# A change to a kernel

A Trainium2 kernel in raw Bass. Each change is traced through the code before it is run; then its result is given, and at the end why.

## The inputs

From the reference program:

~~~python
D_MODEL = 1024
BATCH = 1
SEQ = 256
DEPTH = 1
HEAD_DIM = 64
NSA_HEADS = 8
NSA_GROUPS = 2
NSA_REP = NSA_HEADS // NSA_GROUPS
CMP_BLOCK = 32
CMP_STRIDE = 16
CMP_HIDDEN = 256
SEL_BLOCK = 64
SEL_TOPK = 16
NSA_WINDOW = 512
NSA_QBLOCK = 128
SWA_HEADS = 8
SWA_KV_HEADS = 2
SWA_REP = SWA_HEADS // SWA_KV_HEADS
SWA_WINDOW = 128
SWA_QBLOCK = 128
D_FF = 4 * D_MODEL
NUM_BUCKETS = 32
MAX_DISTANCE = 1024
N_BIAS_HEADS = NSA_HEADS + SWA_HEADS
RMS_EPS = 1e-6
NSA_Q_DIM = NSA_HEADS * HEAD_DIM
NSA_KV_DIM = NSA_GROUPS * HEAD_DIM
SWA_Q_DIM = SWA_HEADS * HEAD_DIM
SWA_KV_DIM = SWA_KV_HEADS * HEAD_DIM
IN_SIZES = (NSA_Q_DIM,) + (NSA_KV_DIM,) * 6 + (3 * NSA_HEADS, SWA_Q_DIM, SWA_KV_DIM, SWA_KV_DIM, D_MODEL, D_MODEL)
IN_DIM = int(sum(IN_SIZES))
IN_OFFSETS = tuple(int(o) for o in np.cumsum(IN_SIZES)[:-1])
DEPTH_2 = 2
N_A_LAYERS = DEPTH_2 // 2
N_B_LAYERS = DEPTH_2 - N_A_LAYERS
POOL_WINDOWS = (2, 4, 8, 16)
N_POOL_GROUPS = len(POOL_WINDOWS)
HEAD_DIM_2 = 128
def setup_inputs(seed=0):
    out = dict(first_inputs(seed))
    for name, value in second_inputs(seed + 1).items():
        if name != "x":
            out[name + "_2"] = value
    return out
def setup_inputs(seed=0):
    import zlib
    import numpy as np
    out = dict(_drawn_inputs(seed))
    spreads = {}
    factors = {'attn_sinks': 6.858, 'kv_norm_2': 4.908, 'k_norm_2': 8.0, 'q_norm_2': 8.0}
    for name, (base, spread) in spreads.items():
        noise = np.random.default_rng([zlib.crc32(name.encode()), seed]).standard_normal(out[name].shape)
        drawn = base * np.exp(spread * noise) if base else spread * noise
        out[name] = jnp.asarray(drawn.astype(out[name].dtype))
    for name, factor in factors.items():
        out[name] = (out[name] * factor).astype(out[name].dtype)
    return out
~~~

## The kernel

This version passes the check below. Parts that the changes do not touch are left out, as marked.

~~~python
from contextlib import ExitStack
import math
import numpy as np
import concourse.bass as bass
from concourse import mybir
F32 = mybir.dt.float32
F32R = mybir.dt.float32r
ALU = mybir.AluOpType
ACT = mybir.ActivationFunctionType
AX = mybir.AxisListType
P = 128
T = 256
D = 1024
KT = D // P
# ... lines 15 to 19 left out
SLOT = 2048
# ... lines 21 to 23 left out
NMOD = 20
# ... lines 25 to 43 left out
MLP_ORDER = [("g", 0, 0), ("g", 0, 1)]
# ... lines 45 to 52 left out
    return sum(32 if m in TWO_LOADS else 16 for m in range(n % 3, n + 1, 3))
PAIR_MODS = [(0, 1), (2, 3), (4, 5), (6, 7), (18, 19), (8, 17), (9, 10), (11, 12), (13, 14), (15, 16)]
# ... lines 55 to 69 left out
PIECES = []
WINDOW = {}
# ... lines 72 to 103 stand in the diff
    if _where[0] in START:
        PIECES_AT[START[_where[0]] + _where[1]] = _r[0]
    else:
        WINDOW[_where] = _r
# ... lines 108 to 161 left out
def build(nc, A, cst_dram, onehot_dram, dmask_dram, band_dram, bias_dram, out):
    with ExitStack() as ctx:
        def sb(name, shape, dt=F32):
            return ctx.enter_context(nc.sbuf_tensor(name, shape, dt))
        def sem(name):
            return ctx.enter_context(nc.semaphore(name))
# ... lines 168 to 173 left out
        acc = sb("acc", [P, 3, SLOT])
        xt = sb("xt", [P, 2, D])
        full = sb("full", [P, KT, T])
        uhi = sb("uhi", [P, KT, T], F32R)
        ulo = sb("ulo", [P, KT, T], F32R)
# ... lines 179 to 184 left out
        vec = sb("vec", [P, 112])
        adab = sb("adab", [P, NMOD * KT])
        mods = sb("mods", [P, NMOD, KT])
        scal = sb("scal", [P, 8, KT])
        st = sb("st", [P, 2, 8])
        csilu = sb("csilu", [P, KT])
        eps = sb("eps", [P, 1])
# ... lines 192 to 197 left out
        bank = [ctx.enter_context(nc.psum_tensor(f"bank{i}", [P, 512], F32)) for i in range(8)]
        def const(name):
            return cst[:, CST[name][0]:CST[name][1]]
        ident, ones = const("ident"), const("ones")
        SA = {"ffn0": 0, "ffn1": 2, "kv": 3, "ffn2": 4, "moba": 5, "ffn3": 6}
# ... lines 203 to 236 left out
        mix_t = cols(mix, 0, 2, D)
        wide_t = cols(wide, 0, 2, D)
        def xs_of(e):
            return mix_t if e else wide_t
        act_g = cols(mix, 0, 2, 256)
        hf2 = cols(mix, 512, 2, 256)
        hf5 = cols(mix, 0, 2, 512)
        full2 = cols(mix, 0, KT, T)
# ... lines 245 to 272 left out
        f_root = sem("f_root")
# ... lines 274 to 276 left out
        lo_done = sem("lo_done")
        pe_done = sem("pe_done")
        ada_used = sem("ada_used")
        ada_sum = sem("ada_sum")
        mods_done = sem("mods_done")
# ... lines 282 to 288 left out
        x_ready = sem("x_ready")
# ... lines 290 to 295 stand in the diff
        u2_hi = sem("u2_hi")
# ... lines 297 to 360 left out
        act_own = sem("act_own")
# ... lines 362 to 377 left out
        def vrow(name):
            return slice(VEC[name], VEC[name] + 8)
# ... lines 380 to 418 left out
        def hidden_bank(name, i, t):
            return bank[t] if i == 0 else bank[4 + t]
        F_END = {1: START["mlp"], 2: START["ffn0"], 3: START["pool"], 4: START["ffn1"], 5: START["kv"],
                 6: START["wq"], 7: START["ffn3"], 8: N_SLOTS}
        F_ROW = {1: 1, 2: 2, 3: 0, 4: 1, 5: 2, 6: 1, 7: 2, 8: 0}
# ... lines 424 to 431 stand in the diff
            else:
                eng.wait_ge(f_ready, 3 * (v - 1) + 2 * t + c + 1)
        @block.sync
        def _(sp):
            def slot(n, view, src):
                if before(n):
                    sp.wait_ge(lo_done, before(n))
# ... lines 439 to 441 left out
            def job(j):
                pair, k = j // KT, j % KT
                rows = slice(k * P, k * P + P)
# ... lines 445 to 597 left out
        def _(pe):
# ... lines 599 to 604 left out
            def u_part(o, n, k, wk, t, start, stop):
                return mm3(o, uhi[:, k, tokens(t)], ulo[:, k, tokens(t)], v4(whi, n)[:, wk, :], v4(wlo, n)[:, wk, :],
                           start, stop)
            def partition_sum(r):
                pair, which, mod, half, at, col = PIECES[r]
                pe.wait_ge(ada_used, KT * (pair + 1))
# ... lines 611 to 617 stand in the diff
                else:
                    ins = nc.tensor.matmul(bank[at][:], ones, a[:, 512 * half:512 * half + 512], start=True, stop=True)
                ins.then_inc(ada_sum, 1)
            def piece(n):
                if n in PIECES_AT:
                    pe.wait_ge(mods_done, PIECES_AT[n])
# ... lines 624 to 667 stand in the diff
                pe.wait_ge(lo_done, n + 1)
# ... lines 669 to 671 left out
                ins.then_inc(pe_done, 1)
# ... lines 673 to 913 left out
            def first_values(i):
                pair = [(u, *units[u]) for u in (2 * i, 2 * i + 1)]
# ... lines 916 to 966 left out
            for q in range(4):
# ... lines 968 to 977 left out
                ins.then_inc(pe_done, 1)
# ... lines 979 to 981 left out
            b = START["mlp"]
            first_chunk(b, 1, [hidden_bank("mlp", 0, t) for t in range(2)])
            for i in range(1, MLP_N):
                o = [hidden_bank("mlp", i, t) for t in range(2)]
                if i == 1:
                    window_taken(1)
                if i > 1:
                    pe.wait_ge(h_full, 2 * i)
                u_slot(b + MLP_AT["g", i, 0], 0, o)
                turn_h(2 * i - 2, i - 1, hf5, 0)
# ... lines 992 to 1001 left out
            def ffn(name, e):
# ... lines 1003 to 1012 left out
                for i in range(1, FFN_N):
                    o = [hidden_bank(name, i, t) for t in range(2)]
                    if i > 1:
                        pe.wait_ge(h_full, 2 * (c0 + i))
                    elif name == "ffn2":
                        pe.wait_ge(k_done, 2)
                    if i == 1 and e in (2, 4):
                        window_taken(e)
                    u_slot(b + FFN_AT["g", i, 0], 0, o)
                    if i == 1 and name == "ffn2":
                        pe.wait_ge(k_done, 4)
                    turn_h(p0 + i - 1, c0 + i - 1, hf2, 0)
# ... lines 1025 to 1038 left out
            def windows(t, c):
                pe.wait_ge(pool_h, 2 * t + c + 1)
                for k in range(4):
                    kk = 4 * c + k
# ... lines 1043 to 1046 left out
                ins.then_inc(u_turned, 1)
            def windows_across():
                pe.wait_ge(x_ready, 12)
                for kk in range(KT):
                    nc.tensor.matmul(bank[2 + kk // 4][:, kk % 4 * P:kk % 4 * P + 16], wide_t[:, 0, kk * P:(kk + 1) * P],
# ... lines 1052 to 1058 stand in the diff
                                      ulo[:, 2 * g + k, tokens(t)], v8(whi, n)[:, 2 * g + k, :],
                                      v8(wlo, n)[:, 2 * g + k, :], k == 0, k == 1)
                    ins.then_inc(pe_done if t and c else f_ready, 1)
            n = START["pool"]
            pe.wait_ge(pool_in, 32)
# ... lines 1064 to 1076 stand in the diff
                for h in range(2):
# ... lines 1078 to 1080 left out
                ins.then_inc(done, 1)
            b = START["kv"]
            first_chunk(b, 5, bank[4:6])
# ... lines 1084 to 1090 stand in the diff
                turn_heads(p, k_t, bank[4 + p], k_turned)
# ... lines 1092 to 1146 left out
        def _(act):
            own = [0]
            def link(ins):
                own[0] += 1
                ins.then_inc(act_own, 1)
                act.wait_ge(act_own, own[0])
            def conv(n):
                if n >= N_SLOTS:
                    return
                act.wait_ge(loaded[ring(n)], filled(n))
                if before(n):
                    act.wait_ge(pe_done, before(n))
                if n in QUERY_SLOTS:
                    for g in range(2):
                        ins = nc.scalar.activation(paired(whi, n, g), grouped(raw, n, g), ACT.Copy)
                else:
                    ins = nc.scalar.activation(whi[:, ring(n), :], raw[:, ring(n), :], ACT.Copy)
                ins.then_inc(hi_done, 1)
            def conv_tiles(n):
                act.wait_ge(loaded[ring(n)], filled(n))
                for k in range(4):
                    nc.scalar.activation(paired_tile(whi, n, k), grouped_tile(raw, n, k),
                                         ACT.Copy).then_inc(hi_done if k == 3 else tile_hi, 1)
            LN_EXP, SILU, GELU = "natural_log_exp_and_others", "silu_and_others", "gelu_apprx_tanh_and_others"
            def cell(t, at):
# ... lines 1172 to 1223 stand in the diff
            act.wait_ge(eps_ready, 1)
# ... lines 1225 to 1228 left out
            nc.scalar.activation(st[:, :, 3], st[:, :, 3], ACT.Exp, scale=-0.5).then_inc(root0, 1)
            def first_high(c):
                for t in range(2):
                    act.wait_ge(u_full, 2 * c + t + 1)
# ... lines 1233 to 1355 left out
            def y_high(c):
                for q in (2 * c, 2 * c + 1):
                    act.wait_ge(y_turned, q + 1)
                    nc.scalar.activation(uhi[:, 2 * q:2 * q + 2, :], bank[4 + q][:], ACT.Copy).then_inc(y_hi, 1)
            act.wait_ge(pe_done, UP + 3)
# ... lines 1361 to 1363 left out
            act.wait_ge(pe_done, UP + 4)
            y_high(1)
# ... lines 1366 to 1372 stand in the diff
                    act.wait_ge(pe_done, PIECE_SLOT[p - 2] + 1)
                nc.scalar.activation(hb(p)[0], bank[6][:], ACT.Copy).then_inc(h_hi, 1)
# ... lines 1375 to 1381 stand in the diff
                if kind == "g" and i > 0:
# ... lines 1383 to 1387 left out
                if at > 0:
# ... lines 1389 to 1395 stand in the diff
                    if (kind, q) == ("g", 0) and i > 0:
                        h_high(p0 + i - 1)
                    if (kind, q) == ("g", 1):
                        act.wait_ge(pe_done, b + at + 1)
# ... lines 1400 to 1408 left out
            for t in range(2):
# ... lines 1410 to 1432 stand in the diff
                    s = slice(h * P, (h + 1) * P)
# ... lines 1434 to 1472 left out
            act.wait_ge(pe_done, b + 4)
# ... lines 1474 to 1479 left out
            act.wait_ge(pe_done, b + 6)
# ... lines 1481 to 1487 stand in the diff
                heads_copy(p, k2, bank[4 + p], k_turned, k_done)
            act.wait_ge(pe_done, b + 8)
            u2_high(1)
            conv(b + 10)
            nc.scalar.preload_act_table_set(SILU)
# ... lines 1493 to 1499 stand in the diff
            q_take(0, 4, [(t, bank[t][:]) for t in range(2)])
# ... lines 1501 to 1505 left out
            act.wait_ge(pe_done, b + 3)
# ... lines 1507 to 1544 left out
            act.wait_ge(s_pv, NU + 8)
# ... lines 1546 to 1552 stand in the diff
            own = [0]
            def link(ins):
                own[0] += 1
                ins.then_inc(dve_own, 1)
                dve.wait_ge(dve_own, own[0])
            def job(j):
                pair, k = j // KT, j % KT
# ... lines 1560 to 1569 left out
            def conv(n):
                if n >= N_SLOTS:
                    return
                dve.wait_ge(hi_done, n + 1)
                if n in QUERY_SLOTS:
                    for g in range(2):
                        ins = nc.vector.tensor_tensor(paired(wlo, n, g), grouped(raw, n, g),
                                                      paired(whi, n, g).bitcast(F32), ALU.subtract)
                else:
                    ins = nc.vector.tensor_tensor(wlo[:, ring(n), :], raw[:, ring(n), :],
                                                  whi[:, ring(n), :].bitcast(F32), ALU.subtract)
                ins.then_inc(lo_done, 1)
                for j in JOBS_AT.get(n, ()):
                    job(j)
            def conv_half(n, half):
                if half == 0:
                    dve.wait_ge(hi_done, n + 1)
                s = slice(SLOT // 2 * half, SLOT // 2 * (half + 1))
                ins = nc.vector.tensor_tensor(wlo[:, ring(n), s], raw[:, ring(n), s], whi[:, ring(n), s].bitcast(F32),
                                              ALU.subtract)
                if half:
                    ins.then_inc(lo_done, 1)
# ... lines 1592 to 1594 left out
            GAIN_OF = {1: ("ffn0", norm_g(0, 0)), 7: ("ffn1", norm_g(0, 2)),
# ... lines 1596 to 1598 left out
            def take_sums(pieces):
# ... lines 1600 to 1606 stand in the diff
                        dve.wait_ge(row_in[f"c{m}"], 16)
                        c = crow[ROW_OF[m]][:, 512 * half:512 * half + 512]
                        nc.vector.scalar_tensor_tensor(out=c, in0=bank[at][:], scalar=0.0 if m == 3 else 1.0, in1=c,
                                                       op0=ALU.add, op1=ALU.add).then_inc(mods_done, 1)
# ... lines 1611 to 1624 stand in the diff
            def take_window(v, parts=(0, 1)):
                take_sums([r for part in parts for r in WINDOW.get((v, part), ())])
            def add_x(v, t, c):
                s = slice(512 * c, 512 * c + 512)
                w = F_WEIGHT[v] if v in F_WEIGHT else st[:, t, 7:8]
                wait_f(dve, v, t, c)
# ... lines 1631 to 1676 stand in the diff
            dve.wait_ge(mix_pre_done, 1)
            dve.wait_ge(root0, 1)
            for c in range(2):
                for t in range(2):
                    s = slice(512 * c, 512 * c + 512)
                    nc.vector.tensor_scalar(wide_t[:, t, s], xt[:, t, s], st[:, t, 3:4], None, ALU.mult).then_inc(u0_ready, 1)
# ... lines 1683 to 1861 left out
            conv(b + 3)
# ... lines 1863 to 1869 stand in the diff
                dve.wait_ge(h_hi, p + 1)
                nc.vector.tensor_tensor(hb(p)[1], bank[6][:], hb(p)[0].bitcast(F32), ALU.subtract).then_inc(h_lo, 1)
            for at, (kind, i, q) in enumerate(MLP_ORDER[:-2]):
# ... lines 1873 to 1877 left out
                take_piece(b + at)
            b = START["ffn0"]
            dve.wait_ge(row_in["mlp_post"], 16)
            turn(2, b, scal[:, SA["ffn0"], :], mods[:, 0, :])
            take_window(2)
            conv(b + 2)
            def gains_on_angles(r):
                dve.wait_ge(rotary_in, 64 * (r + 1))
# ... lines 1886 to 1910 left out
            def pool_input(t):
                dve.wait_ge(pool_root, t + 1)
                for c in range(2):
                    s = slice(512 * c, 512 * c + 512)
                    link(nc.vector.scalar_tensor_tensor(out=wide_t[:, t, s], in0=xt[:, t, s], scalar=st[:, t, 3:4],
                                                        in1=crow[4][:, s], op0=ALU.mult, op1=ALU.mult))
# ... lines 1917 to 1923 stand in the diff
# ... lines 1924 to 1932 left out
# ... lines 1933 to 1944 stand in the diff
            b = START["kv"]
            turn(5, b, scal[:, SA["kv"], :], mods[:, 18, :])
# ... lines 1947 to 1954 stand in the diff
                link(nc.vector.tensor_tensor(dst, src, cos, ALU.mult))
# ... lines 1956 to 1992 left out
# ... lines 1993 to 1999 stand in the diff
                dve.wait_ge(q_taken, t + 1)
# ... lines 2001 to 2050 left out
def kernel(**inputs):
# ... lines 2052 to 2061 left out
    for name, a in tables.items():
        arrays[name] = a
        tabs.append(nc.dram_tensor(name, a.shape, F32, kind="ExternalInput").ap())
# ... lines 2065 to 2069 left out
~~~

## The check

Each version is built for the chip and then run in the instruction-level simulator with its race detector on. The run must end, and the outputs must be finite and agree with the reference within bounds. A version can fail by a data race, a semaphore race, a deadlock, NaN or inf, wrong values, a read of memory that it has not written, or a refusal by the build. The simulator fills memory that was never written with NaN and refuses most reads of bytes that still belong to an earlier tile.

## Change 1, to the kernel above

~~~diff
--- before.py
+++ after.py
@@ -72,32 +72,35 @@
 PIECES_AT = {}
 PAIR_SUMMED = {}
 def _piece(mod, half, b, col):
-    pair = next(p for p, mods in enumerate(PAIR_MODS) if mod in mods)
-    PIECES.append((pair, PAIR_MODS[pair].index(mod), mod, half, b, col))
+    first = mod[0] if half in ("sum", "turn") else mod
+    pair = next(p for p, mods in enumerate(PAIR_MODS) if first in mods)
+    PIECES.append((pair, PAIR_MODS[pair].index(first), mod, half, b, col))
     PAIR_SUMMED[pair] = len(PIECES)
-for _where, _pieces in (((1, 0), ((0, None, 7, 0), (1, None, 7, 8))),
+for _where, _pieces in (((1, 0), (((0, 1), "sum", 7, 0),)),
+                        (("mlp", 3), (((0, 1), "turn", 7, 0),)),
                         (("mlp", 10), ((2, 0, 7, 0),)),
                         (("mlp", 12), ((2, 1, 7, 0),)),
                         (("mlp", 14), ((3, 0, 7, 0),)),
                         (("mlp", 16), ((3, 1, 7, 0),)),
-                        ((2, 0), ((4, 0, 6, 0), (4, 1, 7, 0))),
-                        ((2, 1), ((5, 0, 4, 0), (5, 1, 5, 0))),
-                        (("ffn0", 3), ((6, None, 7, 0),)),
-                        (("ffn0", 5), ((7, None, 7, 0),)),
-                        ((3, 0), ((18, None, 7, 0),)),
-                        ((3, 1), ((19, None, 7, 8),)),
+                        ((2, 0), ((4, 0, 6, 0), (4, 1, 7, 0), (5, 0, 4, 0), (5, 1, 5, 0))),
+                        (("ffn0", 3), (((6, 7), "sum", 7, 0),)),
+                        (("ffn0", 5), (((6, 7), "turn", 7, 0),)),
+                        (("ffn0", 20), (((18, 19), "sum", 7, 0),)),
+                        (("ffn0", 22), (((18, 19), "turn", 7, 0),)),
                         ((4, 0), ((8, 0, 4, 0),)),
                         ((4, 1), ((8, 1, 5, 0),)),
                         (("ffn1", 3), ((17, 0, 7, 0),)),
                         (("ffn1", 5), ((17, 1, 7, 0),)),
-                        ((5, 0), ((9, None, 7, 0),)),
-                        ((5, 1), ((10, None, 7, 8),)),
-                        (("ffn2", 4), ((11, 0, 7, 0),)),
-                        (("ffn2", 6), ((11, 1, 7, 0),)),
-                        (("ffn2", 8), ((12, None, 7, 0),)),
-                        ((6, 0), ((13, None, 7, 0),)),
-                        ((6, 1), ((15, None, 6, 0), (14, 0, 4, 0), (14, 1, 5, 0))),
-                        (("wq", 2), ((16, None, 7, 0),))):
+                        (("ffn1", 20), (((9, 10), "sum", 7, 0),)),
+                        (("ffn1", 22), (((9, 10), "turn", 7, 0),)),
+                        ((5, 0), ((11, 0, 7, 0), (11, 1, 6, 0))),
+                        (("ffn2", 4), (((12,), "sum", 7, 0),)),
+                        (("ffn2", 6), (((12,), "turn", 7, 0),)),
+                        (("ffn2", 20), (((13,), "sum", 7, 0),)),
+                        (("ffn2", 22), (((13,), "turn", 7, 0),)),
+                        ((6, 0), ((14, 0, 4, 0), (14, 1, 5, 0))),
+                        ((6, 1), (((15, 16), "sum", 6, 0),)),
+                        (("wq", 2), (((15, 16), "turn", 7, 0),))):
     _r = range(len(PIECES), len(PIECES) + len(_pieces))
     for _args in _pieces:
         _piece(*_args)
@@ -290,6 +293,7 @@
         u0_ready = sem("u0_ready")
         u_turned = sem("u_turned")
         u_full = sem("u_full")
+        u_made = sem("u_made")
         u_hi = sem("u_hi")
         u_lo = sem("u_lo")
         u2_full = sem("u2_full")
@@ -424,8 +428,19 @@
         F_WEIGHT = {3: 0.5, 4: 1.0, 5: 0.5, 6: 0.5, 7: 1.0, 8: 0.5}
         def f_bank(v, t, c):
             return bank[(4 if v == 7 else 0) + 2 * t + c]
-        def turned(e):
-            return e - (e > 3)
+        TURNS = {0: 0, 1: 4, 2: 12, 3: 20, 4: 24, 5: 32, 6: 40, 7: 48}
+        SCALED = {2: 4, 4: 7, 5: 10, 6: 13, 7: 16}
+        MADE = {1: 0, 2: 4, 4: 8, 5: 12, 6: 16, 7: 20}
+        UNITS = [(t, 4 * c + 2 * h) for c in range(2) for t in range(2) for h in range(2)]
+        def unit_bank(e, i):
+            t, k = UNITS[i]
+            if e == 5:
+                return bank[k // 2][:, t * T:(t + 1) * T]
+            even0, even, odd = (4, 6, 5) if e == 1 else (0, 3, 2)
+            return bank[odd if i % 2 else even if i else even0][:, 0:T]
+        def unit_u(buf, i):
+            t, k = UNITS[i]
+            return buf[:, k:k + 2, t * P:(t + 1) * P]
         def wait_f(eng, v, t, c):
             if t == 1 and c == 1:
                 eng.wait_ge(pe_done, F_END[v])
@@ -611,7 +626,18 @@
                 if r == 0:
                     pe.wait_ge(cst_rest, 16)
                 a = acc[:, pair % 2, which * D:(which + 1) * D]
-                if half is None:
+                if half == "sum":
+                    for c in range(2 * len(mod)):
+                        ins = nc.tensor.matmul(bank[at][32 * c:32 * c + 32, :], ones[:, 0:32],
+                                               acc[:, pair % 2, which * D + 512 * c:which * D + 512 * c + 512], start=True,
+                                               stop=True, skip_group_check=True)
+                elif half == "turn":
+                    pe.wait_ge(mods_done, r)
+                    n = 64 * len(mod)
+                    for j in range(4):
+                        ins = nc.tensor.transpose(bank[at][:, j * P:j * P + n], acc[0:n, pair % 2, j * P:(j + 1) * P],
+                                                  ident[0:n, 0:n])
+                elif half is None:
                     for j in range(KT):
                         ins = nc.tensor.matmul(bank[at][:, col + j:col + j + 64], a[:, j * P:(j + 1) * P], ones[:, 0:64],
                                                start=True, stop=True)
@@ -624,44 +650,78 @@
                     partition_sum(PIECES_AT[n])
             def window(v, part):
                 for r in WINDOW.get((v, part), ()):
-                    if v != 4 and r and r == WINDOW.get((v, 0), WINDOW[v, part])[0]:
+                    if r and r == WINDOW[v, 0][0]:
                         pe.wait_ge(mods_done, r)
                     partition_sum(r)
             def window_taken(v):
                 pe.wait_ge(mods_done, max(WINDOW[w][-1] for w in WINDOW if w[0] == v) + 1)
-            def turn_u(e, t):
-                for c in range(2):
-                    pe.wait_ge(u0_ready, 4 * turned(e) + 2 * t + c + 1)
-                    for k in range(4):
-                        ins = nc.tensor.transpose(bank[2 * t + c][:, k * P:(k + 1) * P],
-                                                  xs_of(e)[:, t, 512 * c + k * P:512 * c + (k + 1) * P], ident)
-                    ins.then_inc(u_turned, 1)
+            def turn_unit(e, i):
+                t, kk = UNITS[i]
+                c = kk // 4
+                if e == 1:
+                    pe.wait_ge(x_ready, 2 * t + c + 1)
+                elif t == 0:
+                    pe.wait_ge(u0_ready, SCALED[e] + 1)
+                    pe.wait_ge(x_ready, 4 * (e - 1) + 2 + i)
+                else:
+                    pe.wait_ge(u0_ready, SCALED[e] + 2 + c)
+                for k in range(2):
+                    to, s = unit_bank(e, i)[:, k * P:(k + 1) * P], slice((kk + k) * P, (kk + k + 1) * P)
+                    if e == 1:
+                        ins = nc.tensor.transpose(to, xt[:, t, s], ident)
+                    elif t == 0:
+                        ins = nc.tensor.matmul(to, xt[:, 0, s], mix_t[:, 0, 0:P], start=True, stop=True)
+                    else:
+                        ins = nc.tensor.transpose(to, mix_t[:, t, s], ident)
+                ins.then_inc(u_turned, 1)
             def keep_busy(count, o):
                 for _ in range(count):
                     nc.tensor.transpose(o[:, 0:P], ident, ident)
+            BUSY = {1: (0, 8), 2: (0, 0), 4: (0, 4), 5: (0, 4), 6: (0, 0), 7: (8, 4)}
             def first_chunk(n, e, o):
+                before_turn, behind = BUSY[e]
+                spare = bank[1] if e == 7 else bank[7] if e == 5 else bank[6]
+                def part(t, q, k):
+                    return u_part(o[t][:], n + q, 4 * q + k, k, t, q == 0 and k == 0, q == 1 and k == 3)
                 window(e, 0)
-                if e == 2:
-                    keep_busy(18, bank[5])
-                turn_u(e, 0)
+                keep_busy(before_turn, spare)
+                turn_unit(e, 0)
+                turn_unit(e, 1)
                 window(e, 1)
-                if e == 1:
-                    keep_busy(10, bank[6])
-                if e == 4:
-                    pe.wait_ge(x_ready, 16)
-                    keep_busy(8, bank[3])
-                if e in (5, 7):
-                    keep_busy(10 if e == 5 else 14, bank[3 if e == 7 else 6])
-                for t in range(2):
-                    for q in range(2):
-                        pe.wait_ge(lo_done, n + q + 1)
-                        pe.wait_ge(u_lo, 4 * e + 2 * t + q + 1)
-                        for k in range(4):
-                            ins = u_part(o[t][:], n + q, 4 * q + k, k, t, q == 0 and k == 0, q == 1 and k == 3)
-                        if t == 1:
-                            ins.then_inc(pe_done, 1)
-                        if t == 0 and q == 0:
-                            turn_u(e, 1)
+                keep_busy(behind, spare)
+                first = TURNS[e] + 1
+                pe.wait_ge(lo_done, n + 1)
+                pe.wait_ge(u_lo, first)
+                part(0, 0, 0)
+                part(0, 0, 1)
+                pe.wait_ge(u_lo, first + 1)
+                part(0, 0, 2)
+                turn_unit(e, 2)
+                turn_unit(e, 3)
+                part(0, 0, 3)
+                pe.wait_ge(u_lo, first + 2)
+                part(1, 0, 0)
+                part(1, 0, 1)
+                turn_unit(e, 4)
+                pe.wait_ge(u_lo, first + 3)
+                part(1, 0, 2)
+                turn_unit(e, 5)
+                part(1, 0, 3).then_inc(pe_done, 1)
+                pe.wait_ge(lo_done, n + 2)
+                pe.wait_ge(u_lo, first + 4)
+                part(0, 1, 0)
+                part(0, 1, 1)
+                turn_unit(e, 6)
+                pe.wait_ge(u_lo, first + 5)
+                part(0, 1, 2)
+                turn_unit(e, 7)
+                part(0, 1, 3)
+                pe.wait_ge(u_lo, first + 6)
+                part(1, 1, 0)
+                part(1, 1, 1)
+                pe.wait_ge(u_lo, first + 7)
+                part(1, 1, 2)
+                part(1, 1, 3).then_inc(pe_done, 1)
                 piece(n)
                 piece(n + 1)
             def u_slot(n, q, o):
@@ -1052,7 +1112,7 @@
                                      band[:, kk // 2, P:144], start=kk % 4 == 0, stop=False, skip_group_check=True)
             def pooled(t):
                 for c in range(2):
-                    pe.wait_ge(u_lo, 12 + 2 * t + c + 1)
+                    pe.wait_ge(u_lo, TURNS[3] + 2 * t + c + 1)
                     for g in (2 * c, 2 * c + 1):
                         for k in range(2):
                             ins = mm3(bank[2 * t + c][:, (g % 2) * T:(g % 2 + 1) * T], uhi[:, 2 * g + k, tokens(t)],
@@ -1064,13 +1124,13 @@
             keep_busy(16, bank[7])
             windows(0, 0)
             windows(0, 1)
-            window(3, 0)
+            keep_busy(16, bank[7])
             pe.wait_ge(lo_done, n + 1)
             pooled(0)
             windows_across()
             windows(1, 0)
             windows(1, 1)
-            window(3, 1)
+            keep_busy(14, bank[7])
             pooled(1)
             ffn("ffn1", 4)
             def turn_heads(p, src, o, done):
@@ -1084,7 +1144,7 @@
             window_taken(5)
             u_slot(b + 2, 0, bank[6:8])
             u_slot(b + 3, 1, bank[6:8])
-            pe.wait_ge(u2_full, 4)
+            pe.wait_ge(u2_full, 2)
             u_slot(b + 4, 0, bank[0:2])
             pe.wait_ge(k_rotated, 2)
             for p in (0, 1):
@@ -1172,52 +1232,103 @@
                 return st[:, t, at:at + 1]
             def square(src, junk, t, at):
                 return nc.scalar.activation(junk, src, ACT.Square, accum_out=cell(t, at))
+            def mean_half(t, at):
+                own[0] += 1
+                nc.scalar.activation(cell(t, at + 2), cell(t, at), ACT.Identity, bias=eps[:],
+                                     scale=1.0 / D).then_inc(act_own, 1)
             def root(t, at):
-                link(nc.scalar.activation(cell(t, at + 2), cell(t, at), ACT.Identity, bias=eps[:], scale=1.0 / D))
                 link(nc.scalar.activation(cell(t, at + 3), cell(t, at + 1), ACT.Ln, bias=cell(t, at + 2), scale=1.0 / D))
                 return nc.scalar.activation(cell(t, at + 3), cell(t, at + 3), ACT.Exp, scale=-0.5)
             def half_of(buf, t, c):
                 return buf[:, t, 512 * c:512 * c + 512]
-            def norm(v, t, parts=(0, 1)):
-                for c in parts:
-                    if v:
-                        act.wait_ge(x_ready, 4 * (v - 1) + 2 * t + c + 1)
-                    link(square(half_of(xt, t, c), half_of(xs_of(v), t, c), t, c))
-                if 1 not in parts:
-                    return
-                link(root(t, 0))
-                for c in range(2):
-                    nc.scalar.activation(half_of(xs_of(v), t, c), half_of(xt, t, c), ACT.Copy,
-                                         scale=cell(t, 3)).then_inc(u0_ready, 1)
-            def post(v):
-                for t in range(2):
-                    for c in range(2):
-                        wait_f(act, v, t, c)
-                        link(square(f_bank(v, t, c)[:], half_of(mix_t, t, c), t, 4 + c))
+            def squares(v, t, c):
+                act.wait_ge(x_ready, 4 * (v - 1) + 2 * t + c + 1)
+                link(square(half_of(xt, t, c), half_of(mix_t, t, c), t, c))
+                if c == 0:
+                    mean_half(t, 0)
+            def post_half(v, t, c):
+                wait_f(act, v, t, c)
+                link(square(f_bank(v, t, c)[:], half_of(mix_t, t, c), t, 4 + c))
+                if c == 0:
+                    mean_half(t, 4)
+                else:
                     root(t, 4).then_inc(f_root, 1)
-            def u_high(e, t):
-                for c in range(2):
-                    act.wait_ge(u_full, 4 * turned(e) + 2 * t + c + 1)
-                    s = slice(4 * c, 4 * c + 4)
-                    nc.scalar.activation(uhi[:, s, t * P:(t + 1) * P], full[:, s, t * P:(t + 1) * P],
-                                         ACT.Copy).then_inc(u_hi, 1)
-            def turn(v, n, normed=False, silu=False):
-                if v != 1:
-                    conv(n + 1)
-                if normed:
-                    post(v)
-                norm(v, 0)
-                if v != 1:
-                    norm(v, 1, parts=(0,))
-                u_high(v, 0)
-                if v == 1:
-                    conv(n + 1)
-                    norm(v, 1, parts=(0,))
-                norm(v, 1, parts=(1,))
+            def full_unit(e, i, g, shift):
+                act.wait_ge(u_turned, TURNS[e] + i + 1)
+                t, kk = UNITS[i]
+                for k in range(2):
+                    o, at = unit_bank(e, i)[:, k * P:(k + 1) * P], slice(kk + k, kk + k + 1)
+                    to = full[:, kk + k, t * P:(t + 1) * P]
+                    if shift is None:
+                        ins = nc.scalar.activation(to, o, ACT.Copy, scale=g[:, at])
+                    else:
+                        ins = nc.scalar.activation(to, o, ACT.Identity, bias=shift[:, at], scale=g[:, at])
+                link(ins)
+            def high_unit(e, i):
+                if i % 2:
+                    act.wait_ge(u_made, MADE[e] + i // 2 + 1)
+                nc.scalar.activation(unit_u(uhi, i), unit_u(full, i), ACT.Copy).then_inc(u_hi, 1)
+            def scaled(c):
+                nc.scalar.activation(half_of(mix_t, 1, c), half_of(xt, 1, c), ACT.Copy, scale=cell(1, 3)).then_inc(u0_ready, 1)
+            def normed_u(v, g, shift, silu=False):
+                squares(v, 0, 0)
+                squares(v, 0, 1)
+                link(root(0, 0))
+                nc.scalar.activation(mix_t[:, 0, 0:P], ident, ACT.Copy, scale=cell(0, 3)).then_inc(u0_ready, 1)
+                squares(v, 1, 0)
+                full_unit(v, 0, g, shift)
+                high_unit(v, 0)
+                squares(v, 1, 1)
+                high_unit(v, 1)
+                link(root(1, 0))
+                scaled(0)
+                full_unit(v, 2, g, shift)
+                high_unit(v, 2)
+                high_unit(v, 3)
+                scaled(1)
                 if silu:
                     nc.scalar.preload_act_table_set(SILU)
-                u_high(v, 1)
+                full_unit(v, 4, g, shift)
+                high_unit(v, 4)
+                high_unit(v, 5)
+                full_unit(v, 6, g, shift)
+                high_unit(v, 6)
+                high_unit(v, 7)
+            def turn(v, n, g, shift, normed=False, silu=False):
+                conv(n + 1)
+                if normed:
+                    for t in range(2):
+                        for c in range(2):
+                            post_half(v, t, c)
+                normed_u(v, g, shift, silu)
                 conv(n + 2)
+            def turn_plain(n, g):
+                post_half(1, 0, 0)
+                post_half(1, 0, 1)
+                post_half(1, 1, 0)
+                post_half(1, 1, 1)
+                full_unit(1, 0, g, None)
+                high_unit(1, 0)
+                high_unit(1, 1)
+                conv(n + 1)
+                full_unit(1, 2, g, None)
+                high_unit(1, 2)
+                high_unit(1, 3)
+                squares(1, 0, 0)
+                squares(1, 0, 1)
+                full_unit(1, 4, g, None)
+                high_unit(1, 4)
+                high_unit(1, 5)
+                conv(n + 2)
+                full_unit(1, 6, g, None)
+                high_unit(1, 6)
+                high_unit(1, 7)
+                squares(1, 1, 0)
+                squares(1, 1, 1)
+                for t in range(2):
+                    link(root(t, 0))
+            def norm_gain(name):
+                return scal[:, SA[name], :]
             for n, (dst, src) in enumerate(const_loads()):
                 act.dma_start(dst, src).then_inc(consts_in if n else mix_pre_in, 16)
             nc.scalar.preload_act_table_set(LN_EXP)
@@ -1366,7 +1477,7 @@
             conv(b + 2)
             conv(b + 3)
             conv(b + 4)
-            turn(1, b + 4, normed=True)
+            turn_plain(b + 4, vec[:, vrow("mlp_pre")])
             def h_high(p):
                 act.wait_ge(h_turned, p + 1)
                 if p >= 2:
@@ -1375,7 +1486,7 @@
             def take_hidden(i):
                 act.wait_ge(pe_done, START["mlp"] + MLP_AT["g", i, 1] + 1)
                 for t in range(2):
-                    link(nc.scalar.activation(hf5[:, t, :], hidden_bank("mlp", i, t)[:], ACT.Relu))
+                    link(nc.scalar.activation(hf5[:, t, :], hidden_bank("mlp", i, t)[:], ACT.Relu, scale=cell(t, 3)))
                     nc.scalar.activation(hf5[:, t, :], hf5[:, t, :], ACT.Square).then_inc(h_full, 1)
             b = START["mlp"]
             for at, (kind, i, q) in enumerate(MLP_ORDER[:-2]):
@@ -1389,7 +1500,7 @@
                     conv(b + at + 3)
                 elif at == 0:
                     conv(b + 3)
-            turn(2, b + len(MLP_ORDER), normed=True, silu=True)
+            turn(2, b + len(MLP_ORDER), norm_gain("ffn0"), mods[:, 0, :], normed=True, silu=True)
             def ffn(name):
                 b, p0, c0 = START[name], PIECE0[name], CHUNK0[name]
                 for at, (kind, i, q) in enumerate(FFN_ORDER[:-2]):
@@ -1410,23 +1521,20 @@
                 for c in range(2):
                     act.wait_ge(x_ready, 8 + 2 * t + c + 1)
                     link(square(half_of(xt, t, c), half_of(mix_t, t, c), t, c))
+                    if c == 0:
+                        mean_half(t, 0)
                 root(t, 0).then_inc(pool_root, 1)
                 if t == 1:
                     conv(n + 2)
                 for c in range(2):
-                    act.wait_ge(u_turned, 12 + 2 * t + c + 1)
+                    act.wait_ge(u_turned, TURNS[3] + 2 * t + c + 1)
                     nc.scalar.activation(uhi[:, 4 * c:4 * c + 4, t * P:(t + 1) * P],
                                          bank[2 * t + c][:].rearrange("p (k n) -> p k n", k=4), ACT.Copy).then_inc(u_hi, 1)
-            norm(4, 0)
-            norm(4, 1, parts=(0,))
-            u_high(4, 0)
-            norm(4, 1, parts=(1,))
-            nc.scalar.preload_act_table_set(SILU)
-            u_high(4, 1)
+            normed_u(4, norm_gain("ffn1"), mods[:, 6, :], silu=True)
             conv(n + 3)
             ffn("ffn1")
             b = START["kv"]
-            turn(5, b)
+            turn(5, b, norm_gain("kv"), mods[:, 18, :])
             def k_part(c, t):
                 src, dst = bank[4 + 2 * c + t], k_t[:, t, 512 * c:512 * c + 512]
                 for h in range(4):
@@ -1481,7 +1589,7 @@
             take_v(0)
             conv(b + 8)
             act.wait_ge(pe_done, b + 7)
-            act.wait_ge(u2_full, 4)
+            act.wait_ge(u2_full, 2)
             u2_high(0)
             conv(b + 9)
             for p in (2, 3):
@@ -1493,7 +1601,7 @@
             take_v(1)
             ffn("ffn2")
             b = START["wq"]
-            turn(6, b)
+            turn(6, b, norm_gain("moba"), mods[:, 12, :])
             conv(b + 3)
             act.wait_ge(pe_done, b + 2)
             act.wait_ge(ada_used, N_JOBS)
@@ -1546,7 +1654,7 @@
             o_high(uhi[:, 6:8, :], bank[3][:])
             for i in range(5, 9):
                 conv(b + i)
-            turn(7, b + 8, silu=True)
+            turn(7, b + 8, norm_gain("ffn3"), mods[:, 15, :], silu=True)
             ffn("ffn3")
         @block.vector
         def _(dve):
@@ -1600,7 +1708,17 @@
                 dve.wait_ge(ada_sum, pieces[-1] + 1)
                 for r in pieces:
                     pair, which, m, half, at, col = PIECES[r]
-                    if half is None:
+                    if half == "sum":
+                        n = 64 * len(m)
+                        nc.vector.tensor_copy(acc[0:n, pair % 2, 0:512], bank[at][0:n, :]).then_inc(mods_done, 1)
+                    elif half == "turn":
+                        rows = bank[at][:].rearrange("p (j c x) -> p c j x", j=4, c=4)
+                        for i, mm in enumerate(m):
+                            ins = nc.vector.tensor_tensor(mods[:, mm, :].rearrange("p (c j) -> p c j", c=2),
+                                                          rows[:, 2 * i:2 * i + 2, :, 0],
+                                                          adab[:, KT * mm:KT * mm + KT].rearrange("p (c j) -> p c j", c=2), ALU.add)
+                        ins.then_inc(mods_done, 1)
+                    elif half is None:
                         nc.vector.tensor_tensor(mods[:, m, :], bank[at][:, col:col + KT], adab[:, KT * m:KT * m + KT],
                                                 ALU.add).then_inc(mods_done, 1)
                     else:
@@ -1611,14 +1729,17 @@
                 dve.wait_ge(mods_done, pieces[-1] + 1)
                 for r in pieces:
                     m, half = PIECES[r][2:4]
+                    if half == "sum":
+                        continue
                     if m == 4:
                         dve.wait_ge(pool_in, 32)
                         c = slice(512 * half, 512 * half + 512)
                         link(nc.vector.tensor_tensor(crow[4][:, c], crow[4][:, c], pool_g[:, c], ALU.mult))
-                    if m in GAIN_OF:
-                        name, g = GAIN_OF[m]
-                        link(nc.vector.scalar_tensor_tensor(out=scal[:, SA[name], :], in0=mods[:, m, :], scalar=1.0,
-                                                            in1=g, op0=ALU.add, op1=ALU.mult))
+                    for mm in m if half == "turn" else (m,):
+                        if mm in GAIN_OF:
+                            name, g = GAIN_OF[mm]
+                            link(nc.vector.scalar_tensor_tensor(out=scal[:, SA[name], :], in0=mods[:, mm, :], scalar=1.0,
+                                                                in1=g, op0=ALU.add, op1=ALU.mult))
             def take_piece(n):
                 if n in PIECES_AT:
                     take_sums([PIECES_AT[n]])
@@ -1631,46 +1752,73 @@
                 link(nc.vector.scalar_tensor_tensor(out=mix_t[:, t, s], in0=f_bank(v, t, c)[:], scalar=w,
                                                     in1=crow[F_ROW[v]][:, s], op0=ALU.mult, op1=ALU.mult))
                 nc.vector.tensor_tensor(xt[:, t, s], xt[:, t, s], mix_t[:, t, s], ALU.add).then_inc(x_ready, 1)
-            def affine(dst, t, c, g, shift, done):
+            def full_unit(e, i, g, shift, tiles=(0, 1)):
+                t, kk = UNITS[i]
+                dve.wait_ge(u_turned, TURNS[e] + i + 1)
                 if shift is None:
-                    s = slice(4 * c, 4 * c + 4)
-                    nc.vector.tensor_tensor(dst[:, s, t * P:(t + 1) * P],
-                                            bank[2 * t + c][:].rearrange("p (k n) -> p k n", k=4),
-                                            g[:, s].unsqueeze(2).to_broadcast([P, 4, P]), ALU.mult).then_inc(done, 1)
+                    nc.vector.tensor_tensor(unit_u(full, i), unit_bank(e, i).rearrange("p (k n) -> p k n", k=2),
+                                            g[:, kk:kk + 2].unsqueeze(2).to_broadcast([P, 2, P]), ALU.mult).then_inc(u_made, 1)
                     return
-                for k in range(4):
-                    kk = 4 * c + k
-                    ins = nc.vector.tensor_scalar(dst[:, kk, t * P:(t + 1) * P], bank[2 * t + c][:, k * P:(k + 1) * P],
-                                                  g[:, kk:kk + 1], shift[:, kk:kk + 1], ALU.mult, ALU.add)
-                ins.then_inc(done, 1)
-            def make_full(e, t, g, shift):
-                for c in range(2):
-                    dve.wait_ge(u_turned, 4 * e + 2 * t + c + 1)
-                    affine(full, t, c, g, shift, u_full)
-            def u_low(e, t):
-                for c in range(2):
-                    dve.wait_ge(u_hi, 4 * e + 2 * t + c + 1)
-                    s = slice(4 * c, 4 * c + 4)
-                    nc.vector.tensor_tensor(ulo[:, s, t * P:(t + 1) * P], full[:, s, t * P:(t + 1) * P],
-                                            uhi[:, s, t * P:(t + 1) * P].bitcast(F32), ALU.subtract).then_inc(u_lo, 1)
+                for k in tiles:
+                    at = slice(kk + k, kk + k + 1)
+                    ins = nc.vector.tensor_scalar(full[:, kk + k, t * P:(t + 1) * P], unit_bank(e, i)[:, k * P:(k + 1) * P],
+                                                  g[:, at], shift[:, at], ALU.mult, ALU.add)
+                if tiles[-1] == 1:
+                    ins.then_inc(u_made, 1)
+            def low_unit(e, i):
+                dve.wait_ge(u_hi, TURNS[e] + i + 1)
+                nc.vector.tensor_tensor(unit_u(ulo, i), unit_u(full, i), unit_u(uhi, i).bitcast(F32),
+                                        ALU.subtract).then_inc(u_lo, 1)
             def add_all(v):
                 for t in range(2):
                     if v not in F_WEIGHT:
                         dve.wait_ge(f_root, 2 * (v - 1) + t + 1)
                     for c in range(2):
                         add_x(v, t, c)
+            def made_u(v, n, g, shift, early):
+                full_unit(v, 1, g, shift, (0,))
+                low_unit(v, 0)
+                full_unit(v, 1, g, shift, (1,))
+                low_unit(v, 1)
+                if not early:
+                    conv_half(n + 1, 0)
+                full_unit(v, 3, g, shift)
+                low_unit(v, 2)
+                low_unit(v, 3)
+                if not early:
+                    conv_half(n + 1, 1)
+                full_unit(v, 5, g, shift)
+                low_unit(v, 4)
+                low_unit(v, 5)
+                full_unit(v, 7, g, shift)
+                low_unit(v, 6)
+                low_unit(v, 7)
             def turn(v, n, g, shift):
                 if v == 2:
                     conv(n + 1)
                 add_all(v)
-                if v == 6:
-                    take_window(6, parts=(0,))
-                make_full(v, 0, g, shift)
-                u_low(v, 0)
-                if v != 2:
-                    conv(n + 1)
-                make_full(v, 1, g, shift)
-                u_low(v, 1)
+                made_u(v, n, g, shift, v == 2)
+            def turn_plain(n, g):
+                dve.wait_ge(f_root, 1)
+                add_x(1, 0, 0)
+                add_x(1, 0, 1)
+                full_unit(1, 1, g, None)
+                low_unit(1, 0)
+                low_unit(1, 1)
+                dve.wait_ge(f_root, 2)
+                add_x(1, 1, 0)
+                conv_half(n + 1, 0)
+                full_unit(1, 3, g, None)
+                low_unit(1, 2)
+                low_unit(1, 3)
+                conv_half(n + 1, 1)
+                full_unit(1, 5, g, None)
+                low_unit(1, 4)
+                low_unit(1, 5)
+                add_x(1, 1, 1)
+                full_unit(1, 7, g, None)
+                low_unit(1, 6)
+                low_unit(1, 7)
             nc.vector.memset(eps[:], EPS).then_inc(eps_ready, 1)
             dve.wait_ge(mix_pre_t, 1)
             nc.vector.tensor_copy(vec[:, 0:8], bank[7][:, 384:392]).then_inc(mix_pre_done, 1)
@@ -1863,7 +2011,7 @@
             conv(b + 4)
             b = START["mlp"]
             dve.wait_ge(row_in["mix_post"], 16)
-            turn(1, b, vec[:, vrow("mlp_pre")], None)
+            turn_plain(b, vec[:, vrow("mlp_pre")])
             take_window(1)
             conv(b + 2)
             def h_low(p):
@@ -1917,7 +2065,7 @@
                     nc.vector.tensor_tensor(wide_t[:, t, s], wide_t[:, t, s], crow[3][:, s], ALU.add).then_inc(pool_h, 1)
             def pool_low(t):
                 for c in range(2):
-                    dve.wait_ge(u_hi, 12 + 2 * t + c + 1)
+                    dve.wait_ge(u_hi, TURNS[3] + 2 * t + c + 1)
                     s = slice(4 * c, 4 * c + 4)
                     nc.vector.tensor_tensor(ulo[:, s, t * P:(t + 1) * P], bank[2 * t + c][:].rearrange("p (k n) -> p k n", k=4),
                                             uhi[:, s, t * P:(t + 1) * P].bitcast(F32), ALU.subtract).then_inc(u_lo, 1)
@@ -1933,12 +2081,7 @@
             add_half(4, 0)
             pool_low(1)
             add_half(4, 1)
-            make_full(4, 0, scal[:, SA["ffn1"], :], mods[:, 6, :])
-            u_low(4, 0)
-            conv(n + 2)
-            make_full(4, 1, scal[:, SA["ffn1"], :], mods[:, 6, :])
-            u_low(4, 1)
-            take_window(3)
+            made_u(4, n + 1, scal[:, SA["ffn1"], :], mods[:, 6, :], False)
             take_window(4)
             conv(n + 3)
             ffn("ffn1")
@@ -1947,8 +2090,11 @@
             take_window(5)
             conv(b + 2)
             for t in range(2):
-                for c in range(2):
-                    affine(full2, t, c, scal[:, SA["ffn2"], :], mods[:, 9, :], u2_full)
+                for k in range(KT):
+                    ins = nc.vector.tensor_scalar(full2[:, k, t * P:(t + 1) * P],
+                                                  bank[k // 2][:, t * T + k % 2 * P:t * T + (k % 2 + 1) * P],
+                                                  scal[:, SA["ffn2"], k:k + 1], mods[:, 9, k:k + 1], ALU.mult, ALU.add)
+                ins.then_inc(u2_full, 1)
             def rotate(dst, src, turned, cos, sin):
                 nc.vector.tensor_tensor(turned[..., 0:64], src[..., 64:P], sin[..., 0:64], ALU.mult)
                 link(nc.vector.tensor_tensor(turned[..., 64:P], src[..., 0:64], sin[..., 64:P], ALU.mult))
@@ -1993,7 +2139,7 @@
             ffn("ffn2")
             b = START["wq"]
             turn(6, b, scal[:, SA["moba"], :], mods[:, 12, :])
-            take_window(6, parts=(1,))
+            take_window(6)
             conv(b + 2)
             conv(b + 3)
             for t in range(2):
~~~

### Trace

1. Hunks in order.
- Piece tables: "sum"/"turn" pieces for pairs of mods; mods 11, 14, 5 and 18/19 move; banks 4 to 7.
- New semaphore `u_made`.
- Tables `TURNS`, `SCALED`, `MADE`, `UNITS`, plus `unit_bank` and `unit_u`.
- `partition_sum`: four 32-row sums into one bank, then four transposes of `acc[0:n, pair % 2, ...]`.
- PE: `turn_unit` replaces `turn_u`; `first_chunk` is interleaved by unit; `BUSY`/`spare` choose filler banks.
- Pool: `window(3, *)` becomes filler in bank 7. `u2_full` counts 2 instead of 4.
- ACT: `mean_half`, `squares`, `post_half`, `full_unit`, `high_unit`, `normed_u`, `turn_plain`; `scale=cell(t, 3)` in the MLP Relu.
- DVE: sum/turn branches, `full_unit`, `low_unit`, `made_u`, `turn_plain`, the `full2` loop, `take_window(6)` moved.

2. The sum/turn pieces. For (0, 1), c = 0..3 reads `acc` columns 0..2047 and writes rows 0..127 of bank 7. DVE waits `ada_sum`, copies `bank[at][0:n, :]` to `acc[0:n, 0, 0:512]` and increments `mods_done` to 1. The turn is r = 1 and has `pe.wait_ge(mods_done, r)`, so it reads the copy. Output column j*128 + 32c holds mod c//2, half c%2, tile j, and `rows[:, 2*i:2*i+2, :, 0]` selects exactly that. Does the (12,) copy into columns 0:512 destroy mod 11? Both halves of mod 11 were summed as earlier pieces, and `dve.wait_ge(ada_sum, pieces[-1] + 1)` covers them. For (13,), mod 14 sits at columns 1024 and up, untouched. `JOBS_AT` is computed in lines left out; no finding rests on it.

3. Unit counts. `TURNS`: 0 for e = 0; pool gets 4 at offset 20; each unit turn gets 8: 4..12 for e = 1, 12..20 for e = 2, 24..32 for e = 4. These agree with one `u_turned`, `u_hi` and `u_lo` increment per unit. `u_made` takes 4 per turn from odd units: 0, 4, 8, 12, 16, 20 agree. `SCALED`: `u0_ready` receives 4 in the first turn, then 3 per turn (identity, two halves): 4, 7, 10, 13, 16 agree.

4. Turn 1 on PE waits `pe.wait_ge(x_ready, 2 * t + c + 1)`, values 1, 3, 2, 4 in unit order. DVE `turn_plain` issues `add_x` for (0,0) and (0,1), then (1,0), and (1,1) only after units 1, 3 and 5 are lowered. Units 4 and 5 need only value 2, so unit 6 at value 4 can be reached. Banks are 4 for unit 0, 5 for odd units, 6 for later even ones, with filler in bank 6 before unit 2 writes there. Reuse of bank 5 by unit 3 follows `u_lo` first+1, which follows DVE's read of unit 1. This turn can progress on the printed waits.

5. Relu with `cell(t, 3)`: u is x times the gain with no norm, and the scale is positive and applied per token before the square. `link(root(t, 0))` precedes the take. That agrees with normalising first.

6. Turn 2 on PE. `UNITS` has c outermost, then t, then h, giving:
i = 0 (0,0), 1 (0,2), 2 (1,0), 3 (1,2), 4 (0,4), 5 (0,6), 6 (1,4), 7 (1,6).
For t = 0 the wait is `pe.wait_ge(x_ready, 4 * (e - 1) + 2 + i)`. With e = 2: i = 0 waits for 6, i = 1 for 7, i = 4 for 10, i = 5 for 11. Can `x_ready` reach 10 there?

7. Count of `x_ready`. `add_x` increments it once, four times per v. The consumers agree: `squares` waits `4 * (v - 1) + 2 * t + c + 1`, at most 4v; the pool waits `8 + 2 * t + c + 1` for v = 3; `windows_across` waits for 12; the removed e = 4 line waited for 16. After DVE's `add_all(2)` the value is therefore 8. i = 0 (6) and i = 1 (7) pass. i = 4 needs 10.

8. Could the third round of adds supply 9 and 10 before PE needs them? DVE runs `add_all(2)` and then `made_u(2, ...)`. Its `full_unit(2, 5)` has `dve.wait_ge(u_turned, TURNS[e] + i + 1)` = 12 + 5 + 1 = 18. PE has given 12 + 4 = 16 after units 0 to 3 and is held at `turn_unit(e, 4)`. DVE therefore stops there. The adds for v = 3 come later on its own queue and also need ffn0's output from PE, whose queue is held. ACT in `normed_u` stops at `full_unit(v, 4, ...)`, waiting for `u_turned` 17. DVE and ACT wait on PE, and PE waits on DVE: a closed cycle that depends on no timing.

9. Is an escape possible through `e`? `first_chunk` is called with e = 2 for ffn0, and only e = 1 takes the other branch; e = 4, 5, 6 and 7 repeat the pattern (18 against 16 for e = 4). No printed line adds extra `x_ready` increments, and the `wait_ge` threshold has no cap.

10. Filler banks. In `first_chunk` for e = 5, `window(5, 0)` puts (11, 0) over all of bank 7 and (11, 1) in bank 6. `keep_busy(4, spare)` follows with `spare` = bank 7 and transposes the identity into columns 0:128. DVE's `take_window(5)` runs after `made_u`, whose last `u_turned` wait lies behind that filler. It would read identity values as the sums of mod 11: a second fault giving wrong values, far later than ffn0. For e = 4 the filler uses bank 6 while (8, *) use 4 and 5; for e = 7 it uses bank 1, free of pieces.

11. Operands: DVE writes `acc` in SBUF and reads one PSUM input per instruction; the K = 128 matmuls into 32-row groups start at partitions 0, 32, 64 and 96. The `u2_full` counts (2) agree among DVE, PE and ACT. None of these stops the build.

12. Weighing. The `x_ready` threshold of 10 against a reachable 8 is met first and on every schedule, at the turn before ffn0. The mod 11 overwrite is never reached. The forecast is a hang: PE held at unit 4 of turn 2, ACT and DVE held on `u_turned`.

Verdict before the run: it deadlocks (chance of passing: 4 in 100).

### Result

The version deadlocked.

~~~text
DeadlockException: Deadlock detected!
simulate(): machine quiescent with 35 timeline(s) still parked — deadlock:
  core 0 I-10393: parked on SemWait { wait: SyncWait { sync_type: semaphore, id: 142, ant_name: Some("u_turned"), wait_mode: sem_ge_imm, wait_value: Some(18), wait_reg: None }, receive_overhead_ns: 7 }
  core 0 I-258: parked on SemWait { wait: SyncWait { sync_type: semaphore, id: 119, ant_name: Some("lo_done"), wait_mode: sem_ge_imm, wait_value: Some(63), wait_reg: None }, receive_overhead_ns: 0 }
  core 0 I-3237: parked on SemWait { wait: SyncWait { sync_type: semaphore, id: 140, ant_name: Some("x_ready"), wait_mode: sem_ge_imm, wait_value: Some(10), wait_reg: None }, receive_overhead_ns: 29 }
[cut]
~~~

## Trying a fix

Steps 6 to 8 found it: `x_ready` 10 is unit 4's wait in turn 2, `u_turned` 18 DVE's. Capping i at 2 gives at most 4e, keeping unit 1's wait for bank 2's add. Step 10's bank 7 overwrite is mended too: filler moves to bank 5.

~~~diff
--- before.py
+++ after.py
@@ -663,5 +663,5 @@
                 elif t == 0:
                     pe.wait_ge(u0_ready, SCALED[e] + 1)
-                    pe.wait_ge(x_ready, 4 * (e - 1) + 2 + i)
+                    pe.wait_ge(x_ready, 4 * (e - 1) + 2 + min(i, 2))
                 else:
                     pe.wait_ge(u0_ready, SCALED[e] + 2 + c)
@@ -681,5 +681,5 @@
             def first_chunk(n, e, o):
                 before_turn, behind = BUSY[e]
-                spare = bank[1] if e == 7 else bank[7] if e == 5 else bank[6]
+                spare = bank[1] if e == 7 else bank[5] if e == 5 else bank[6]
                 def part(t, q, k):
                     return u_part(o[t][:], n + q, 4 * q + k, k, t, q == 0 and k == 0, q == 1 and k == 3)
~~~

Units 0, 1, 4 and 5 now wait for 4(e-1) plus 2, 3, 4 and 4, all supplied before `made_u`, so the cycle opens in every turn. Unit 1 still waits for the add that reads bank 2. Bank 5 receives filler before its own first product starts with `start=True`; its earlier readers have likely finished by then. The remaining risk is a later fault that the hang hid, perhaps in the left-out job placement. Chance of passing: 77 in 100.

The patched version passed the check.

The run confirms that the two edits together let the kernel end with right values; the patched version was not run on a chip. It cures the hang. Units 4 and 5 gain no extra order, since unit 2's `u0_ready` wait already follows all four adds. The bank 5 edit was not tested alone, and the forecast's "likely finished" rests on left-out lines. A zero filler count in `BUSY[5]` would also spare bank 7. The try's sentence on unit 1 does not fit turn 7: there `f_bank` starts at bank 4, so the third add reads bank 6, not bank 2.

## Why change 1 failed

A wait threshold must be reachable without anything that the waiting engine does only after that wait; the code's own counts show that here it was not. Before the change, `turn_u` waited only on `u0_ready`, which followed ACT's `x_ready` waits. Filler must also spare a bank whose sums are not yet taken: earlier it used bank 6 while mod 9's sums lay in bank 7. A chip would hang as well (not run): the hang-debugging page of the Trainium skill lists unsatisfiable semaphore waits as a cause.

The trace in hindsight. The forecast was right. Steps 6 to 8 decided it, and step 9 rightly extends the count to e = 4, where `4 * 3 + 2 + 4` is 18 against 16. `TURNS`, `SCALED` and `MADE` agree with their increments.

Step 10's second fault is real in the code, but no run showed it: the hang came first, and the patched version puts that filler in bank 5 before any run reached it. Step 2 left `JOBS_AT` open; the pass shows no fault there, though its lines remain unprinted.

To carry over. When a wait threshold is built from a loop index, list the index values that actually reach that branch after a reordering, and compare each threshold with the total the producer can post before it needs, directly or through another engine, something that the waiting engine does only after that wait.
